# A change to a kernel

A Trainium2 kernel in raw Bass. Each change is traced through the code before it is run; then its result is given, and at the end why.

## The inputs

From the reference program:

~~~python
D_MODEL = 1024
BATCH = 1
SEQ = 256
DEPTH = 2
POOL_WINDOWS = (2, 4, 8, 16)
POOL_GROUP = 128
POOL_WIDTH = POOL_GROUP * len(POOL_WINDOWS)
ATTN_HEADS = 8
HEAD_DIM = 64
ATTN_WIDTH = ATTN_HEADS * HEAD_DIM
MOBA_BLOCK = 256
MOBA_TOPK = 3
Q_CHUNK = 64
RNN_BLOCKS = 10
RNN_BLOCK = 128
RNN_WIDTH = RNN_BLOCKS * RNN_BLOCK
RNN_CONV = 4
RG_C = 8.0
D_FF = 2816
FFN_CONV = 3
EPS = 1e-6
NEG_INF = -1e30
N_EVEN = (DEPTH + 1) // 2
N_ODD = DEPTH // 2
PLE_DIM = 256
Q_BLOCK = 128
MLA_HEADS = 8
MLA_Q_RANK = 256
MLA_KV_RANK = 128
MLA_NOPE = 64
MLA_ROPE = 32
MLA_V = 64
ROPE_THETA = 10000.0
DIFF_HEADS = 4
DIFF_QK = 64
DIFF_V = 128
WIN_HEADS = 8
WIN_KV_HEADS = 2
WIN_GROUP = WIN_HEADS // WIN_KV_HEADS
WIN_HEAD_DIM = 64
WINDOW = 128
N_ALIBI = DIFF_HEADS + WIN_HEADS
N_BRANCH = 3
BRANCH_WIDTH = 512
CONV_WIDTH = 3
IN_COLS = sum(IN_SPLITS)
_drawn_inputs = setup_inputs
def setup_inputs(seed=0):
    out = dict(first_inputs(seed))
    for name, value in second_inputs(seed + 1).items():
        if name != "x":
            out[name + "_2"] = value
    return out
def setup_inputs(seed=0):
    import zlib
    import numpy as np
    out = dict(_drawn_inputs(seed))
    spreads = {}
    factors = {'pa_q_gain': 4.505,
     'pa_k_gain': 4.939,
     'rg_b_a': 8.0,
     'rg_b_x': 8.0,
     'ffn_conv_b': 3.988,
     'g_q_lora_2': 8.0,
     'g_kv_lora_2': 8.0,
     'g_mla_q_2': 8.0,
     'g_mla_k_2': 8.0,
     'g_diff_q_2': 3.311,
     'g_diff_k_2': 3.445,
     'lam_q1_2': 9.197,
     'lam_q2_2': 8.0,
     'lam_k2_2': 5.05,
     'g_diff_out_2': 3.131,
     'g_win_q_2': 8.0,
     'g_win_k_2': 8.0,
     'conv_b_2': 5.702,
     'g_ple_2': 2.692,
     'g_ple_in_2': 7.198}
    for name, (base, spread) in spreads.items():
        noise = np.random.default_rng([zlib.crc32(name.encode()), seed]).standard_normal(out[name].shape)
        drawn = base * np.exp(spread * noise) if base else spread * noise
        out[name] = jnp.asarray(drawn.astype(out[name].dtype))
    for name, factor in factors.items():
        out[name] = (out[name] * factor).astype(out[name].dtype)
    return out
~~~

## The kernel

This version passes the check below. Parts that the changes do not touch are left out, as marked.

~~~python
from contextlib import ExitStack
import concourse.bass as bass
from concourse import mybir
ALU = mybir.AluOpType
ACT = mybir.ActivationFunctionType
AX = mybir.AxisListType
F32 = mybir.dt.float32
F32R = mybir.dt.float32r
I32 = mybir.dt.int32
P = 128
S = 256
D = 1024
DT = D // P
# ... lines 14 to 35 left out
def kind(stage):
    return stage.rstrip("01") if stage != "pa" else "pa"
# ... lines 38 to 58 left out
def build(nc, W, XT, CON, CON0, VEC, PW, RW, PE_T, POSR, POSC, LAM, OUT, stages=STAGES):
# ... lines 60 to 63 left out
    with ExitStack() as ctx:
# ... lines 65 to 68 left out
        bank = [ctx.enter_context(nc.psum_tensor(f"bank{i}", [P, 512], F32)) for i in range(8)]
# ... lines 70 to 75 left out
        sq = sb("sq", [P, DT, S])
# ... lines 77 to 92 left out
        ot = sb("ot", [P, 2, 512])
# ... lines 94 to 120 left out
        def v_(name, j=0, w=1):
            a, _ = vec_at[name]
            return vec[:, a + j:a + j + w]
        def pair(t, j):
            return t[:, 2 * j:2 * j + 2, :].rearrange("p a n -> p (a n)")
        names = """con_in gain_in vec_in pos_in pa_in pool_in rg_in pe_in out_done
# ... lines 127 to 132 left out
            s_done lp_done exp_done pt_done pt_ev pv_done o_ev od_free od_ss od_root
# ... lines 134 to 139 left out
        sems = {n: sem(n) for n in names}
# ... lines 141 to 162 left out
        hys = [s for s in used if kind(s) == "hy"]
        atts = [s for s in used if kind(s) in ("pa", "hy")]
# ... lines 165 to 170 left out
        def stored(n):
# ... lines 172 to 177 left out
            if "rg" in used and B["rg"] <= n < B["rg"] + UNITS["rg"]:
                return first + B["rg"] + RG_STORED.index(RG_ORDER[n - B["rg"]])
            for a in hys:
# ... lines 181 to 183 left out
        def scaled_before(s):
            return sum(SCALED[kind(a)] for a in used[:used.index(s)])
# ... lines 186 to 191 left out
        LAST = {"pa": [11], "ffn": [32], "rg": [14], "hf": [0, 33], "hy": [26, 28, 30, 34], "ple": [3]}
        gemms = [(s, j) for s in used for j in range(len(LAST[kind(s)]))]
        def ples_of(s):
            return ffs_hf.index(s)
        def acc_ready(eng, s, j, b):
            if b < 3:
                eng.wait_ge(sems["acc_done"], 3 * gemms.index((s, j)) + b + 1)
            else:
                eng.wait_ge(sems["w_used"], B[s] + LAST[kind(s)][j] + 1)
        def acc_free(eng, s, j, b):
            i = gemms.index((s, j))
            if i:
# ... lines 204 to 208 left out
                elif kind(ps) == "hy" and pj < 3:
                    eng.wait_ge(sems["br_up"], 12 * hys.index(ps) + 4 * pj + b + 1)
                elif kind(ps) == "ple":
                    eng.wait_ge(sems["ple_ev"], 4 * ples.index(ps) + b + 1)
                else:
                    eng.wait_ge(sems["x_up"], 4 * NORM[ps] + b + 1)
        PLAN = {
            "pa": dict(groups=8, parts=0, pairs=4, sets=1, maps=8, ogroups=2, opairs=2),
            "hy": dict(groups=30, parts=5, pairs=13, sets=3, maps=24, ogroups=8, opairs=6)}
        def total(s, what):
            n = 0
            for a in atts:
                if a == s:
                    break
# ... lines 223 to 231 stand in the diff
                eng.wait_ge(sems["w_used"], ub + e + 1)
            elif e in (7, 8, 10, 11, 12):
                eng.wait_ge(sems["grp_done"], total(s, "parts") + {7: 1, 8: 2, 10: 3, 11: 4, 12: 5}[e])
            else:
                eng.wait_ge(sems["w_used"], ub + {9: 7, 13: 8, 14: 9, 15: 10, 16: 11, 17: 12}.get(e, e - 5) + 1)
        def scale_no(s, e):
            es = [0, 1, 2, 3] if kind(s) == "pa" else [0, 1, 2, 3, 4, 5, 6, 14, 15]
            return scaled_before(s) + es.index(e) + 1 if e in es else None
        def att_maps(s):
            out = []
            if kind(s) == "pa":
                for h in range(8):
                    p = 64 * (h % 2)
                    out.append(dict(q=[(h // 2, p, 64)], k=[(4 + h // 2, p, 64)], dist="causal", slope=2.0 ** -(h + 1),
                                    v=("pa", h), g=h // 4, slot=h % 4, w=64, sink=None, col=h))
# ... lines 247 to 262 left out
        def value(v, kt):
            which, h = v
            o, w = {"pa": ((h // 4) * 512 + kt * 256 + (h % 4) * 64, 64),
# ... lines 266 to 273 left out
        TURNS = {"pa": {5: [0], 8: [1]}, "hy": {12: [0], 13: [1], 16: [2], 17: [3], 21: [4], 24: [5]}}
# ... lines 275 to 277 left out
        def use_no(s, what):
            n = total(s, "maps") + total(s, "opairs")
# ... lines 280 to 284 left out
        def ot_tiles(s, p):
            if kind(s) == "pa":
                return pair(hf, 2 + p)
            return pair(hf, p) if p < 4 else pair(qk, p - 4)
        cq = ot[:].rearrange("p a (b n) -> p (a b) n", b=2)
        block = ctx.enter_context(nc.Block())
        @block.sync
        def _(sp):
# ... lines 293 to 305 left out
            for n in range(NRAW, N_UNITS):
# ... lines 307 to 316 left out
                elif n == NRAW + 1:
                    sp.dma_start(pa_con, CON0).then_inc(sems["pa_in"], 16)
                    sp.dma_start(wide[:, 13:15].rearrange("p a n -> p (a n)"), PW).then_inc(sems["pool_in"], 16)
                elif n == NRAW + 2:
# ... lines 321 to 331 left out
        def _(act):
# ... lines 333 to 339 left out
            def after(n, i=None):
                if i is None:
                    while state["split"] <= min(n + 3, N_UNITS - 1):
                        split(state["split"])
                        state["split"] += 1
                else:
                    split(n + 3, i)
# ... lines 347 to 355 left out
            def norm(s, between=None):
# ... lines 357 to 373 left out
                for j in range(4):
                    nc.scalar.activation(pair(sq, j), pair(x, j), ACT.Square).then_inc(sems["sq_ready"], 1)
# ... lines 376 to 385 left out
            def ffn(s):
# ... lines 387 to 389 left out
                T = qk[:, 0:4, :]
# ... lines 391 to 453 left out
            def evacuate(s, e, dst, square=None, src=slice(0, 512)):
                c = scale_no(s, e)
                if c is None:
                    group_ready(act, s, e)
                else:
                    act.wait_ge(sems["scaled"], c)
                b = group_of(s, e)
                z = b[:, src]
                if len(dst.shape) == 3:
                    z = z.rearrange("p (a n) -> p a n", a=2)
                last = nc.scalar.activation(dst, z, ACT.Copy)
                if square is not None:
                    last = nc.scalar.activation(square, b[:, src], ACT.Square)
                last.then_inc(sems["in_ev"], 1)
# ... lines 468 to 475 left out
            def set_slot(s, k):
                q = total(s, "pairs") + k
                if k >= 4:
                    act.wait_ge(sems["hst_mm"], q - 3)
                return pair(sq, k % 4)
            def set_root(s, j, dim, count):
                act.wait_ge(sems["hst_mm"], total(s, "pairs") + count)
# ... lines 483 to 485 left out
            def turn(s, u):
# ... lines 487 to 491 left out
                elif kind(s) == "hy" and u[1] < 2:
                    nc.scalar.activation(ot_tiles(s, u[1]), src, ACT.Copy, scale=v_(f"g_dout{s[-1]}"))\
# ... lines 494 to 496 left out
            def softmax(s, i):
                m, n = att_maps(s)[i], total(s, "maps") + i
                act.wait_ge(sems["lp_done"], n + 1)
                for qt in range(2):
                    p = lg[:, i % 2, qt * S:(qt + 1) * S]
                    if m["dist"]:
                        src, sc = p, -1.0
                    else:
                        src, sc = bank[4 + i % 2][:, qt * S:(qt + 1) * S], 1.0
                    if m["sink"] is not None:
                        h = m["sink"]
                        nc.scalar.activation(esink[:, h, qt:qt + 1], v_(f"sink{s[-1]}", h), ACT.Exp,
                                             bias=nm[:, i, qt:qt + 1])
                    last = nc.scalar.activation(p, src, ACT.Exp, bias=nm[:, i, qt:qt + 1], scale=sc,
                                                accum_out=sums[:, m["col"], qt:qt + 1])
                last.then_inc(sems["exp_done"], 1)
# ... lines 513 to 520 left out
            def attention(s, fillers):
                n = PLAN[kind(s)]["maps"]
                for i in range(n + 1):
                    if kind(s) == "hy" and i == n - 2:
                        branch_input(s, 0)
                        branch_input(s, 1)
                    early = i % 2 == 1 and i < n and not att_maps(s)[i]["dist"]
                    if early:
                        softmax(s, i)
# ... lines 530 to 543 stand in the diff
            def to_h(s, src, j):
                nc.scalar.activation(pair(h_hi, j), pair(src, j), ACT.Copy).then_inc(sems["h2hi"], 1)
            def pa(s):
                ub = B[s]
                norm(s)
                for e in range(4):
                    after(ub + e)
                    evacuate(s, e, pair(qk, e), set_slot(s, e))
                set_root(s, 0, 64, 4)
                for e in (4, 5):
                    after(ub + e)
                    token_values(s, e, 512 * (e - 4)).then_inc(sems["in_ev"], 1)
                attention(s, {1: ub + 6, 3: ub + 7})
                act.wait_ge(sems["vec_in"], 16)
                for j in range(2):
                    act.wait_ge(sems["pm_done"], j + 1)
                    for t in range(2):
                        last = nc.scalar.activation(hf[:, 2 * j + t], bank[j][:, t * S:(t + 1) * S], ACT.Copy,
                                                    scale=v_("pool_scale", 2 * j + t))
# ... lines 563 to 575 left out
            def rg(s):
                norm(s)
                c0 = scaled_before(s)
                at = lambda u: B[s] + RG_ORDER.index(u)
                def scaled(u):
                    act.wait_ge(sems["scaled"], c0 + RG_SCALED.index(u) + 1)
# ... lines 582 to 585 left out
                def branch(k):
                    scaled(f"x{k}")
                    for t in range(2):
                        last = nc.scalar.activation(qk[:, t], bank[5][:, t * S:(t + 1) * S], ACT.Identity,
                                                    bias=v_("rgv", 16 * k + 8 * t + 4), scale=v_("rgv", 16 * k + 8 * t + 3))
                    last.then_inc(sems["rtx"], 1)
                after(at("g0"))
# ... lines 593 to 624 left out
                        gelu(k)
                        after(at("o3"))
            def hy(s):
                L, ub, c = hys.index(s), B[s], s[-1]
                norm(s)
                after(ub)
                evacuate(s, 0, ot[:, 0], pair(sq, 0))
                after(ub + 1)
# ... lines 633 to 639 stand in the diff
                                                 scale=1.0 / dim).then_inc(sems["crms"], 1)
                    evacuate(s, e, pair(qk, e - 2), set_slot(s, e - 2))
                act.wait_ge(sems["cf_done"], L + 1)
                nc.scalar.activation(y_hi[:, 0].rearrange("p a n -> p (a n)"), ot[:, 0], ACT.Copy)
                nc.scalar.activation(y_hi[:, 1, 0], ot[:, 1, 0:S], ACT.Copy).then_inc(sems["chi"], 1)
                sqs = lambda k: set_slot(s, k)
                set_root(s, 0, 64, 4)
                evacuate(s, 6, qk[:, 8:10].rearrange("p a n -> p (a n)"), sqs(4))
                after(ub + 6)
                evacuate(s, 7, qk[:, 13:15].rearrange("p a n -> p (a n)"), sqs(5))
                evacuate(s, 8, qk[:, 15:17].rearrange("p a n -> p (a n)"), sqs(6))
                after(ub + 7)
                evacuate(s, 9, qk[:, 17:19].rearrange("p a n -> p (a n)"), sqs(7))
                evacuate(s, 10, qk[:, 19:21].rearrange("p a n -> p (a n)"), sqs(8))
                evacuate(s, 11, qk[:, 21:23].rearrange("p a n -> p (a n)"), sqs(9))
                krs = sqs(10)
                nc.scalar.activation(krs[:, 0:S], cq[:, 3], ACT.Square).then_inc(sems["krsq"], 1)
                evacuate(s, 12, val[:, 1024:1536])
                evacuate(s, 13, val[:, 1536:2048])
# ... lines 659 to 661 left out
                evacuate(s, 14, qk[:, 10:12].rearrange("p a n -> p (a n)"), sqs(11))
# ... lines 663 to 665 left out
                b = bank[(total(s, "groups") + 15) % 2]
                nc.scalar.activation(qk[:, 12], b[:, 0:S], ACT.Copy)
                nc.scalar.activation(sqs(12)[:, 0:S], b[:, 0:S], ACT.Square).then_inc(sems["in_ev"], 1)
# ... lines 669 to 674 stand in the diff
                act.dma_start(val[:, 0:512], PE_T[int(c)]).then_inc(sems["pe_in"], 16)
                act.wait_ge(sems["in_ev"], total(s, "groups") + 30)
                for b in range(3):
# ... lines 678 to 686 left out
                for j in range(4):
                    act.wait_ge(sems["mg_up"], 4 * L + j + 1)
                    to_h(s, sq, j)
# ... lines 690 to 694 left out
            def ple(s):
                L, ub = ples.index(s), B[s]
                norm(s)
                after(ub + 1)
                i = used.index(s) + 1
# ... lines 700 to 706 left out
            def hf_(s):
                L = ples_of(s)
                def embedding():
                    for b in range(4):
                        acc_ready(act, s, 0, b)
                        for t in range(2):
                            nc.scalar.activation(wide[:, 2 * b + t], bank[b][:, t * S:(t + 1) * S], ACT.Copy,
                                                 scale=v_(f"g_ple{s[-1]}", 2 * b + t))
# ... lines 715 to 720 left out
            for s in used:
# ... lines 722 to 727 left out
                else:
                    {"pa": pa, "rg": rg, "hy": hy, "hf": hf_, "ple": ple}[k](s)
        @block.vector
        def _(dve):
# ... lines 732 to 738 left out
            def after(n, i=None):
                if i is None:
                    while state["split"] <= min(n + 3, N_UNITS - 1):
                        split(state["split"])
                        state["split"] += 1
                else:
                    split(n + 3, i)
            def low(s, j):
                dve.wait_ge(sems["hhi_done"], 4 * NORM[s] + j + 1)
                for t in (2 * j, 2 * j + 1):
                    last = V.scalar_tensor_tensor(out=h_lo[:, t], in0=x[:, t], scalar=v_(GAIN[s], t),
                                                  in1=h_hi[:, t].bitcast(F32), op0=ALU.mult, op1=ALU.subtract)
                last.then_inc(sems["h_ready"], 1)
            def onward(s, b):
                i = used.index(s) + 1
# ... lines 754 to 757 left out
            def norm(s, between=None):
# ... lines 759 to 775 left out
                V.tensor_tensor(pair(sq, 0), pair(sq, 0), pair(sq, 3), ALU.add).then_inc(sems["sq_sum"], 1)
# ... lines 777 to 791 left out
            def evacuate(s, e, dst):
                group_ready(dve, s, e)
                z = group_of(s, e)[:].rearrange("p (a n) -> p a n", a=2)
                V.tensor_tensor(dst, z, rinv.unsqueeze(1).broadcast_to([P, 2, S]), ALU.mult).then_inc(sems["in_ev"], 1)
# ... lines 796 to 808 left out
            def ffn(s):
# ... lines 810 to 812 left out
                T = qk[:, 0:4, :]
# ... lines 814 to 887 left out
            def geometry(part):
# ... lines 889 to 901 left out
                elif part == 1:
# ... lines 903 to 921 left out
            def set_scale(s, j):
                dve.wait_ge(sems["hroot"], total(s, "sets") + j + 1)
                V.reciprocal(hr[j], hr[j]).then_inc(sems["hr_ready"], 1)
            def head_norm(s, k, tiles, gains):
                q = total(s, "pairs") + k
                dve.wait_ge(sems["bc_done"], q + 1)
                for j, (t, g) in enumerate(zip(tiles, gains)):
                    last = V.scalar_tensor_tensor(out=qk[:, t], in0=qk[:, t], scalar=g,
                                                  in1=spread_bank(s, k)[:, j * S:(j + 1) * S], op0=ALU.mult, op1=ALU.mult)
                last.then_inc(sems["qk_done"], 1)
            def logits(s, i):
                m, n = att_maps(s)[i], total(s, "maps") + i
# ... lines 934 to 949 left out
            def outputs(s, g):
                K, ms = kind(s), att_maps(s)
                mine = sorted((m for m in ms if m["g"] == g), key=lambda m: m["col"])
                a, n, gg = mine[0]["col"], len(mine), total(s, "ogroups") + g
                dve.wait_ge(sems["pv_done"], gg + 1)
                if mine[0]["sink"] is not None:
                    h = mine[0]["sink"]
                    link(V.tensor_tensor(sums[:, a:a + n], sums[:, a:a + n], esink[:, h:h + n], ALU.add))
                link(V.reciprocal(rec[:, 0:n], sums[:, a:a + n]))
                O = bank[2 + gg % 2]
                pairs = total(s, "opairs")
                if K == "pa" or g >= 4:
                    p = g if K == "pa" else g - 2
                    if p >= 2:
                        dve.wait_ge(sems["pt_done"], use_no(s, ("pair", p - 2)) + 1)
                    src = O[:].rearrange("p (q h d) -> p q h d", q=2, h=4)
                    dst = ot[:, p % 2].rearrange("p (q h d) -> p q h d", q=2, h=4)
                    for q in range(2):
                        last = V.tensor_tensor(dst[:, q], src[:, q], rec[:, 0:4, q].unsqueeze(2).broadcast_to([P, 4, 64]),
                                               ALU.mult)
                    last.then_inc(sems["o_ev"], 1)
                    return
                h, L = g, hys.index(s)
                link(V.tensor_scalar(rec[:, 1], rec[:, 1], lamt[:, 8 + int(s[-1]):9 + int(s[-1])], None, ALU.mult))
                for q in range(2):
                    last = V.tensor_scalar(dtmp[:, q], O[:, q * S + 128:q * S + 256], rec[:, 1, q:q + 1], None, ALU.mult)
                link(last)
                od = ot[:, h // 2].rearrange("p (q h d) -> p q h d", q=2, h=2)[:, :, h % 2]
                for q in range(2):
                    last = V.scalar_tensor_tensor(out=od[:, q], in0=O[:, q * S:q * S + 128], scalar=rec[:, 0, q:q + 1],
                                                  in1=dtmp[:, q], op0=ALU.mult, op1=ALU.subtract)
                last.then_inc(sems["od_free"], 1)
                dve.wait_ge(sems["od_free"], 4 * L + h + 1)
                for q in range(2):
                    link(V.tensor_tensor(dtmp[:, q], od[:, q], od[:, q], ALU.mult))
                last = V.tensor_reduce(odss[:, h], dtmp, AX.X, ALU.add)
                if h == 3:
                    last.then_inc(sems["od_ss"], 1)
            def attention(s, fillers):
                n = PLAN[kind(s)]["maps"]
# ... lines 990 to 995 stand in the diff
                        logits(s, i + 1)
                    if i in fillers:
                        evacuate(s, *fillers[i][1:])
                    if i + 2 < n:
                        logits(s, i + 2)
                    if kind(s) == "hy" and i == 11:
                        L = hys.index(s)
# ... lines 1003 to 1005 left out
                        for p in range(2):
                            for q in range(2):
                                o = ot[:, p].rearrange("p (q h d) -> p q h d", q=2, h=2)[:, q]
                                last = V.tensor_tensor(o, o, odr[:, 2 * p:2 * p + 2, q].unsqueeze(2)
                                                       .broadcast_to([P, 2, 128]), ALU.mult)
                            last.then_inc(sems["o_ev"], 1)
                    for e in (i - 1, i):
                        if ended(s, e) is not None:
                            outputs(s, ended(s, e))
                    if i in fillers:
                        after(fillers[i][0])
            def pa(s):
# ... lines 1018 to 1023 left out
                for name, w, dim in [("pa_gain", 4, 64)] + [(f"{n}{L}", w, dim) for L in range(2) for n, w, dim in (
                        ("g_diff", 4, 64), ("g_win", 4, 64), ("g_mla", 6, 96))]:
                    last = V.tensor_scalar(v_(name, 0, w), v_(name, 0, w), dim ** -0.5, None, ALU.mult)
                link(last)
                set_scale(s, 0)
                for k in range(4):
                    head_norm(s, k, (2 * k, 2 * k + 1), (v_("pa_gain", 2 * k), v_("pa_gain", 2 * k + 1)))
# ... lines 1031 to 1036 left out
            def rg_constants():
# ... lines 1038 to 1049 left out
                V.tensor_scalar(rgh, v_("rgv", 0, 16 * RG_STEPS), 0.5, None, ALU.mult)
                V.tensor_scalar(cneg, t, -4.0, None, ALU.mult).then_inc(sems["rgc_ready"], 1)
            def rg(s):
                norm(s)
                at = lambda u: B[s] + RG_ORDER.index(u)
# ... lines 1055 to 1062 left out
                def conv(k):
                    dve.wait_ge(sems["rtx"], k + 1)
                    for sh in (1, 2, 3):
                        for t in range(2):
                            dst = qk[:, t, sh:S]
                            last = V.scalar_tensor_tensor(out=dst, in0=bank[5][:, t * S:(t + 1) * S - sh],
                                                          scalar=v_("rgv", 16 * k + 8 * t + 3 - sh), in1=dst, op0=ALU.mult,
# ... lines 1070 to 1097 left out
                after(at("g0"))
# ... lines 1099 to 1102 left out
                for k in range(RG_STEPS):
# ... lines 1104 to 1111 left out
                    elif k + 1 < RG_STEPS:
# ... lines 1113 to 1133 left out
            def low_merged(s, j):
                dve.wait_ge(sems["h2hi"], 4 * atts.index(s) + j + 1)
                V.tensor_tensor(pair(h_lo, j), pair(sq, j), pair(h_hi, j).bitcast(F32), ALU.subtract)\
                    .then_inc(sems["h2_ready"], 1)
            def hy(s):
                L, ub, c = hys.index(s), B[s], s[-1]
                norm(s)
                scale_group(s, 0)
                V.tensor_scalar(nsink, v_(f"sink{c}", 0, 8), -1.0, None, ALU.mult)
                after(ub)
                scale_group(s, 1)
                after(ub + 1)
                for e in range(2, 7):
# ... lines 1147 to 1154 stand in the diff
                            last = V.scalar_tensor_tensor(out=cq[:, t], in0=cq[:, t],
                                                          scalar=v_(f"g_cq{c}", t) if j == 0 else v_(f"g_ckv{c}"),
                                                          in1=crs[:, j], op0=ALU.mult, op1=ALU.mult)
                        if j:
                            last.then_inc(sems["cf_done"], 1)
                            V.tensor_scalar(crs[:, 2], cq[:, 3], v_(f"g_krope{c}"), None, ALU.mult)\
# ... lines 1161 to 1163 left out
                for k in range(4):
                    head_norm(s, k, (2 * k, 2 * k + 1), (v_(f"g_diff{c}", 2 * k), v_(f"g_diff{c}", 2 * k + 1)))
# ... lines 1166 to 1172 left out
                gm = lambda t: v_(f"g_mla{c}", t)
                head_norm(s, 4, (17, 18), (gm(4), gm(5)))
                head_norm(s, 5, (13, 14), (gm(0), gm(1)))
                head_norm(s, 6, (15, 16), (gm(2), gm(3)))
                head_norm(s, 7, (19, 20), (gm(6), gm(7)))
                scale_group(s, 15)
                after(ub + 10)
                head_norm(s, 8, (21, 22), (gm(8), gm(9)))
                dve.wait_ge(sems["bc_done"], total(s, "pairs") + 10)
                dve.wait_ge(sems["kro_done"], 2 * L + 2)
                V.tensor_tensor(qk[:, 23:25], crs[:, 2:3].broadcast_to([P, 2, S]),
                                spread_bank(s, 9)[:].rearrange("p (a n) -> p a n", a=2), ALU.mult)\
                    .then_inc(sems["qk_done"], 1)
# ... lines 1186 to 1203 stand in the diff
                            if b == 2:
                                last.then_inc(sems["mg_up"], 1)
                                if j:
                                    low_merged(s, j - 1)
                            elif j == 3:
# ... lines 1209 to 1215 left out
            def ple(s):
                L, ub = ples.index(s), B[s]
                norm(s)
                after(ub + 1)
                i = used.index(s) + 1
# ... lines 1221 to 1231 left out
            for s in used:
# ... lines 1233 to 1236 left out
                else:
                    {"pa": pa, "rg": rg, "hy": hy, "ple": ple}[k](s)
        @block.gpsimd
        def _(pool):
# ... lines 1241 to 1244 left out
            def ffn(s):
                f = ffs.index(s)
# ... lines 1247 to 1253 left out
            def to_h(s, src):
                a = atts.index(s)
# ... lines 1256 to 1258 left out
            def pooling(s):
                pool.wait_ge(sems["in_ev"], total(s, "groups") + 8)
# ... lines 1261 to 1277 left out
            if "pa" in used:
# ... lines 1279 to 1281 left out
            for s in used:
                k = kind(s)
                if k == "pa":
                    pooling(s)
                    to_h(s, hf)
                elif k in ("ffn", "hf"):
                    ffn(s)
                elif k == "rg":
# ... lines 1290 to 1292 left out
                elif k == "hy":
                    L = hys.index(s)
                    pool.wait_ge(sems["chi"], L + 1)
                    low(y_lo[:, 0].rearrange("p a n -> p (a n)"), ot[:, 0], y_hi[:, 0].rearrange("p a n -> p (a n)"))
                    low(y_lo[:, 1, 0], ot[:, 1, 0:S], y_hi[:, 1, 0]).then_inc(sems["c_ready"], 1)
# ... lines 1298 to 1305 left out
        def _(pe):
            T = nc.tensor
            ones = c_("ones")
            def three(out, w, a, start, stop, **kw):
                T.matmul(out, w[0], a[0], start=start, stop=False, **kw)
                T.matmul(out, w[0], a[1], start=False, stop=False, **kw)
                return T.matmul(out, w[1], a[0], start=False, stop=stop, **kw)
# ... lines 1313 to 1337 left out
            def normed(s):
                k = NORM[s]
                if k == 0:
                    pe.wait_ge(sems["con_in"], 16)
                pe.wait_ge(sems["sq_sum"], k + 1)
                for t in range(2):
                    m = T.matmul(bank[6][:, 0:S], ones, sq[:, t], start=t == 0, stop=t == 1)
                if s in atts:
                    for kt in range(2):
                        for t in range(2):
                            m = T.matmul(bank[6][:, S + kt:S + kt + 1], sq[:, t, kt * P:(kt + 1) * P], ones[:, 0:1],
                                         start=t == 0, stop=t == 1)
                m.then_inc(sems["st_done"], 1)
# ... lines 1351 to 1358 stand in the diff
                        last = three(bank[m // 2][:, (m % 2) * S:(m % 2 + 1) * S], cols(n, k * 1024 + m * 128, 128),
                                     act_parts[k], begin and m % 2 == 0 and k == 0, end and k == 1, skip_group_check=True)
                    if end and m in (1, 3, 5):
                        last.then_inc(sems["acc_done"], 1)
                last.then_inc(sems["w_used"], 1)
# ... lines 1364 to 1376 left out
            def y_parts(slot):
                return [(y_hi[:, slot, k], y_lo[:, slot, k]) for k in range(2)]
            def h_parts(j):
                return [(h_hi[:, 2 * j + k], h_lo[:, 2 * j + k]) for k in range(2)]
            def ffn(s):
                f, ub, causal = ffs.index(s), ff_base(s), kind(s) == "ffn"
                def step(s0, i=None):
# ... lines 1384 to 1386 left out
                    if s0:
                        unit(u, i)
                        if s0 >= 2:
                            if causal:
                                pe.wait_ge(sems["cvu"], plus(FF_STEPS * causals.index(s) + s0 - 1, i, 2))
# ... lines 1392 to 1395 left out
                    else:
                        first_unit(s, ba)
                        if causal:
                            normed(s)
# ... lines 1400 to 1402 left out
                    elif s0 == 1:
                        pe.wait_ge(sems["rms_done"], NORM[s] + 1)
                    column_tile(u + 1, 0, bb[:, 0:S])
                    if not causal and s0 == 0:
                        normed(s)
                        embedding_sum(s)
                    column_tile(u + 1, 1, bb[:, S:2 * S]).then_inc(sems["w_used"], 1)
                    if s0 and s0 < FF_STEPS - 2:
                        pe.wait_ge(sems["ffy"], done(0))
                        onto(s, 0 if causal else 1, u + 2, y_parts(0), s0 == 1, False, i)
                if not causal:
                    pe.wait_ge(sems["pe_ready"], ples_of(s) + 1)
                    onto(s, 0, B[s], y_parts(1), True, True)
# ... lines 1416 to 1422 left out
                for s0 in range(FF_STEPS - 3, FF_STEPS):
                    pe.wait_ge(sems["ffy"], FF_STEPS * f + s0 + 1)
                    onto(s, 0 if causal else 1, ub + 22 + s0, y_parts(y_slot(s0)), False, s0 == FF_STEPS - 1)
            def embedding_sum(s):
                pe.wait_ge(sems["est_sum"], ples_of(s) + 1)
                for t in range(2):
                    m = T.matmul(bank[3][:, 0:S], ones, wide[:, 8 + t], start=t == 0, stop=t == 1)
                m.then_inc(sems["est_done"], 1)
# ... lines 1431 to 1442 stand in the diff
                b = group_bank(s, e)
                token_tile(n, 0, 0, 256, b[:, 0:S])
                token_tile(n, 1, 0, 256, b[:, S:2 * S]).then_inc(sems["w_used"], 1)
            def set_stat(s, half, k, pairs, group, before=None):
                if group is not None:
                    pe.wait_ge(sems["in_ev"], total(s, "groups") + group + 1)
                if before:
                    pe.wait_ge(sems[before[0]], before[1])
                for a in range(2):
                    for p, picks in enumerate(pairs):
                        if a < len(picks):
                            (sel, g, first_), t = picks[a]
                            m = T.matmul(bank[6][32 * g:32 * g + 32, half * S:(half + 1) * S], sel, sq[:, (2 * (k + p) + t) % 8],
                                         start=first_, stop=True, skip_group_check=True)
                m.then_inc(sems["hst_mm"], len(pairs))
            def heads(t):
                a = con_at["heads"][0] + 2 - 2 * (t % 2)
                return con[:, a:a + 32], t // 2, t % 2 == 0
            def two(t):
                return [(heads(t), 0), (heads(t + 1), 1)]
# ... lines 1463 to 1469 stand in the diff
                        if a + n < 2:
                            continue
                        o = a + n - 2
                        rows = slice(16 * t, 16 * t + 32)
                        m = T.matmul(spread_bank(s, k + p)[:, o * S:(o + 1) * S], c_("spread")[rows, o * P:(o + 1) * P], hr[j][rows],
# ... lines 1475 to 1477 left out
            def broadcast_ropes(s, j, k, half):
                q = total(s, "pairs") + k
                pe.wait_ge(sems["hr_ready"], total(s, "sets") + j + 1)
                pe.wait_ge(sems["qk_done"], q - 3)
                rows = slice(64 * half, 64 * half + 64)
                for o in range(2):
                    m = T.matmul(spread_bank(s, k)[:, o * S:(o + 1) * S], c_("rspread")[rows, o * P:(o + 1) * P], hr[j][rows],
                                 start=True, stop=True)
                m.then_inc(sems["bc_done"], 1)
            def scores(s, i):
                ms = att_maps(s)
                for j in (i - 2, i - 1):
                    if j >= 0:
                        pe.wait_ge(sems["lp_done" if ms[j]["dist"] else "exp_done"], total(s, "maps") + j + 1)
                n = len(ms[i]["q"])
                for qt in range(2):
                    for a in range(n):
                        for m, b in ((ms[i], bank[4]), (ms[i + 1], bank[5])):
                            (tq, p, w), (tk, _, _) = m["q"][a], m["k"][a]
                            last = T.matmul(b[:, qt * S:(qt + 1) * S], qk[p:p + w, tq, qt * P:(qt + 1) * P],
                                            qk[p:p + w, tk], start=a == 0, stop=a == n - 1)
                            if qt and a == n - 1:
                                last.then_inc(sems["s_done"], 1)
            def transposed(s, u):
# ... lines 1502 to 1505 left out
                if u[0] == "map":
                    pe.wait_ge(sems["exp_done"], total(s, "maps") + u[1] + 1)
                    src = lg[:, u[1] % 2]
                else:
                    pe.wait_ge(sems["o_ev"], total(s, "opairs") + u[1] + 1)
                    src = ot[:, u[1] % 2]
                for qt in range(2):
                    for kt in range(2):
                        m = T.transpose(b[:, kt * S + qt * P:kt * S + qt * P + P], src[:, qt * S + kt * P:qt * S + kt * P + P],
                                        c_("ident"))
                m.then_inc(sems["pt_done"], 1)
            def outputs(s, i):
                m = att_maps(s)[i]
                g = total(s, "ogroups") + m["g"]
                if kind(s) == "hy" and i == 0:
                    pe.wait_ge(sems["in_ev"], total(s, "groups") + 18)
                if m["slot"] == 0 and m["g"] >= 2:
                    if kind(s) == "hy" and m["g"] - 2 < 4:
                        pe.wait_ge(sems["od_free"], 4 * hys.index(s) + m["g"] - 1)
                    else:
                        pe.wait_ge(sems["o_ev"], total(s, "opairs") + m["g"] - 2 - 2 + 1)
                pe.wait_ge(sems["pt_ev"], use_no(s, ("map", i)) + 1)
                b = bank[2 + g % 2]
                for qt in range(2):
                    o = b[:, qt * S + m["slot"] * m["w"]:qt * S + (m["slot"] + 1) * m["w"]]
                    for kt in range(2):
                        last = T.matmul(o, pt[:, i % 2, kt * S + qt * P:kt * S + qt * P + P], value(m["v"], kt),
                                        start=kt == 0, stop=kt == 1)
                if ended(s, i) is not None:
# ... lines 1535 to 1550 stand in the diff
            def half_units(s, n0, e0, count):
                def fill(i):
                    if i >= 2 * count:
# ... lines 1554 to 1562 left out
            def pa(s):
                ub = B[s]
                first_unit(s, bank[0])
                feature_unit(s, ub + 1, 1)
                normed(s)
                for e in range(2, 4):
                    feature_unit(s, ub + e, e)
# ... lines 1570 to 1578 left out
                pe.wait_ge(sems["qk_done"], total(s, "pairs") + 4)
                pe.wait_ge(sems["in_ev"], total(s, "groups") + 6)
# ... lines 1581 to 1583 left out
                for g in range(4):
                    m = T.matmul(bank[g // 2][:, (g % 2) * S:(g % 2 + 1) * S],
# ... lines 1586 to 1590 left out
                for j in range(4):
                    pe.wait_ge(sems["h2_ready"], 4 * atts.index(s) + j + 1)
                    onto(s, 0, ub + 8 + j, h_parts(j), j == 0, j == 3)
            def rg(s):
                rw = wide[:, 0:10].rearrange("p a n -> p (a n)")
                c0 = scaled_before(s)
                at = lambda u: B[s] + RG_ORDER.index(u)
# ... lines 1598 to 1601 left out
                def gate(k):
                    if k == 0:
                        first_unit(s, bank[4])
                        normed(s)
                        return
                    pe.wait_ge(sems["scaled"], c0 + RG_SCALED.index(f"g{k - 1}") + 1)
# ... lines 1608 to 1612 left out
                def gates(k):
# ... lines 1614 to 1618 left out
                    for w in range(4):
                        m = T.matmul(bank[6 + w // 2][:, (w % 2) * S:(w % 2 + 1) * S],
                                     rw[:, (4 * k + w) * P:(4 * k + w + 1) * P], qk[:, w % 2], start=True, stop=True)
                    m.then_inc(sems["rmm"], 1)
                def second(k):
                    pe.wait_ge(sems["ry_ready"], k + 1)
                    onto(s, 0, at(f"o{k}"), y_parts(k % 2), k == 0, k == RG_STEPS - 1)
# ... lines 1626 to 1645 left out
            def hy(s):
                L, ub = hys.index(s), B[s]
                g0, hp, ns = total(s, "groups"), total(s, "pairs"), total(s, "sets")
# ... lines 1649 to 1662 stand in the diff
                def latent_group(e):
                    b = group_bank(s, e)
                    for t in range(2):
# ... lines 1666 to 1695 left out
                feature_unit(s, ub + 9, 14)
# ... lines 1697 to 1705 left out
                pe.wait_ge(sems["qk_done"], hp + 5)
                for t in range(2):
                    m = T.matmul(bank[7][:, t * S:(t + 1) * S], c_("perm"), qk[:, 17 + t], start=True, stop=True)
# ... lines 1709 to 1713 left out
                set_stat(s, 1, 12, [two(4)[:1]], 15)
                token_tile(ub + 11, 1, 0, 256, b[:, S:2 * S]).then_inc(sems["w_used"], 1)
                unit(ub + 12)
# ... lines 1717 to 1724 stand in the diff
                        p = 2 * b + j
# ... lines 1726 to 1733 stand in the diff
                for j in range(4):
                    pe.wait_ge(sems["h2_ready"], 4 * atts.index(s) + j + 1)
                    onto(s, 3, ub + 31 + j, h_parts(j), j == 0, j == 3)
            def ple(s):
# ... lines 1738 to 1744 stand in the diff
                k = kind(s)
                if k in ("ffn", "hf"):
                    ffn(s)
                else:
                    {"pa": pa, "rg": rg, "hy": hy, "ple": ple}[k](s)
def const_table():
# ... lines 1751 to 1759 left out
    put("ones", np.ones((P, P)))
# ... lines 1761 to 1783 left out
    sc = np.ones((16, 3))
# ... lines 1785 to 1791 left out
def kernel(**a):
# ... lines 1793 to 1865 left out
    def tiles(v):
# ... lines 1867 to 1915 left out
~~~

## The check

Each version is built for the chip and then run in the instruction-level simulator with its race detector on. The run must end, and the outputs must be finite and agree with the reference within bounds. A version can fail by a data race, a semaphore race, a deadlock, NaN or inf, wrong values, a read of memory that it has not written, or a refusal by the build. The simulator fills memory that was never written with NaN and refuses most reads of bytes that still belong to an earlier tile. The race detector takes semaphore waits and drains, with what follows from them, as order. Queue order serves between TensorE's matmuls and transposes, except in the row-tile case below; on another engine it does not order a compute instruction's write after an earlier compute instruction's read, whatever the distance. It also counts as data races, when nothing orders them, two engines on one PSUM bank and 32-partition quadrant, reads included; two matmuls from different row tiles of one tiling mode into one bank and quadrant; and two Pool instructions in which different Q7 cores both read or both write the same 16 partitions, the cores being counted from each operand's start partition. A wait on an engine's compute instruction covers its earlier compute instructions. Most reads of SBUF or PSUM bytes last written under another tensor's name are refused, padding included.

## Change 1, to the kernel above

~~~diff
--- before.py
+++ after.py
@@ -223,9 +223,13 @@
                 n += PLAN[kind(a)][what]
             return n
         def spread_bank(s, k):
+            if kind(s) == "hy" and k >= 10:
+                return bank[(2, 3, 7)[k - 10]]
             return bank[2 + (total(s, "pairs") + k) % 4]
+        def group_turns(s):
+            return 4 if kind(s) == "pa" else 10
         def group_of(s, e):
-            return bank[e] if e < 4 else bank[(total(s, "groups") + e) % 2]
+            return bank[e % 4] if e < group_turns(s) else bank[(total(s, "groups") + e) % 2]
         def group_ready(eng, s, e):
             ub = B[s]
             if kind(s) == "pa" or e <= 6:
@@ -530,14 +534,17 @@
                     if i:
                         for u in uses(s, i - 1):
                             turn(s, u)
-                    if i < n and not early:
+                    if i < n and not early and (i or kind(s) == "pa"):
                         softmax(s, i)
-                    if i in fillers:
-                        after(fillers[i])
                     if kind(s) == "hy" and i == 9:
                         act.wait_ge(sems["od_ss"], hys.index(s) + 1)
                         nc.scalar.activation(odr[:], odss[:], ACT.Sqrt, bias=eps, scale=1.0 / 128)\
                             .then_inc(sems["od_root"], 1)
+                    held = (9, n - 1) if kind(s) == "hy" else ()
+                    if i in fillers and i not in held:
+                        after(fillers[i])
+                    if i - 1 in held:
+                        after(fillers[i - 1])
                 if kind(s) == "pa":
                     for u in uses(s, n):
                         turn(s, u)
@@ -633,7 +640,7 @@
                 evacuate(s, 1, ot[:, 1], pair(sq, 1))
                 for e in (2, 3, 4, 5):
                     after(ub + e)
-                    if e == 2:
+                    if e == 3:
                         act.wait_ge(sems["cst_done"], 2 * L + 2)
                         for j, (dim, w) in enumerate(((256, 0), (128, 1))):
                             nc.scalar.activation(crs[:, j], bank[6][:, j * S:(j + 1) * S], ACT.Sqrt, bias=eps,
@@ -669,6 +676,7 @@
                 set_root(s, 2, 64, 13)
                 after(ub + 11)
                 token_values(s, 16, 0).then_inc(sems["in_ev"], 1)
+                softmax(s, 0)
                 token_values(s, 17, 512).then_inc(sems["in_ev"], 1)
                 after(ub + 12)
                 attention(s, {2 * j + 1: ub + 13 + j for j in range(12)})
@@ -990,6 +998,10 @@
                 logits(s, 0)
                 logits(s, 1)
                 if kind(s) == "hy":
+                    gw = lambda t: v_(f"g_win{s[-1]}", t)
+                    head_norm(s, 10, (8, 9), (gw(0), gw(1)))
+                    head_norm(s, 11, (10, 11), (gw(2), gw(3)))
+                    head_norm(s, 12, (12,), (gw(4),))
                     after(B[s] + 12)
                 for i in range(1, n, 2):
                     if i + 1 < n:
@@ -1147,8 +1159,8 @@
                     scale_group(s, e)
                     if e < 6:
                         after(ub + e)
-                    if e in (2, 3):
-                        j, tiles = ((0, (0, 1)), (1, (2,)))[e - 2]
+                    if e in (3, 4):
+                        j, tiles = ((0, (0, 1)), (1, (2,)))[e - 3]
                         dve.wait_ge(sems["crms"], 2 * L + j + 1)
                         link(V.reciprocal(crs[:, j], crs[:, j]))
                         for t in tiles:
@@ -1186,18 +1198,17 @@
                 rotate(qk[:, 17:19], 2, bank[7], 2 * L + 1).then_inc(sems["rope_done"], 1)
                 set_scale(s, 2)
                 after(ub + 11)
-                gw = lambda t: v_(f"g_win{c}", t)
-                head_norm(s, 10, (8, 9), (gw(0), gw(1)))
-                head_norm(s, 11, (10, 11), (gw(2), gw(3)))
-                head_norm(s, 12, (12,), (gw(4),))
                 attention(s, {2 * j + 1: (ub + 13 + j, 18 + j, wide[:, 2 * j:2 * j + 2]) for j in range(12)})
                 for b in range(3):
                     dve.wait_ge(sems["sig_done"], 3 * L + b + 1)
-                    after(ub + 25 + 2 * b)
+                    if b < 2:
+                        after(ub + 25 + 2 * b)
                     for j in range(4):
                         acc_ready(dve, s, b, j)
                         g = pair(wide, 4 * b + j)
                         V.tensor_tensor(g if b else pair(sq, j), g, bank[j][:], ALU.mult).then_inc(sems["br_up"], 1)
+                        if b == 2 and j == 3:
+                            after(ub + 29)
                         if b:
                             dve.wait_ge(sems["br_up"], 12 * L + 4 * b + j + 1)
                             last = V.tensor_tensor(pair(sq, j), pair(sq, j), g, ALU.add)
@@ -1351,8 +1362,8 @@
             def onto(s, j, n, act_parts, begin, end, i=None, free=True, between=None):
                 unit(n, i)
                 for m in range(8):
-                    if between and m == 4:
-                        between()
+                    if between and m in between:
+                        between[m]()
                     if begin and m % 2 == 0 and free:
                         acc_free(pe, s, j, m // 2)
                     for k in range(2):
@@ -1431,12 +1442,14 @@
             def group_bank(s, e):
                 g = total(s, "groups") + e
                 if e >= 4:
-                    pe.wait_ge(sems["in_ev"], g - 3 if e < 6 else g - 1)
+                    pe.wait_ge(sems["in_ev"], g - 3 if e < group_turns(s) or e < 6 else g - 1)
                 return group_of(s, e)
-            def feature_unit(s, n, e):
+            def feature_unit(s, n, e, between=None):
                 unit(n)
                 b = group_bank(s, e)
                 column_tile(n, 0, b[:, 0:S])
+                if between:
+                    between()
                 column_tile(n, 1, b[:, S:2 * S]).then_inc(sems["w_used"], 1)
             def token_unit(s, n, e):
                 unit(n)
@@ -1463,7 +1476,10 @@
             def broadcast(s, j, k, pairs):
                 q = total(s, "pairs") + k
                 pe.wait_ge(sems["hr_ready"], total(s, "sets") + j + 1)
-                if q + len(pairs) > 4:
+                if kind(s) == "hy" and k >= 10:
+                    pe.wait_ge(sems["qk_done"], q)
+                    pe.wait_ge(sems["rope_done"], hys.index(s) + 1)
+                elif q + len(pairs) > 4:
                     pe.wait_ge(sems["qk_done"], q + len(pairs) - 4)
                 for a in range(2):
                     for p, (t, n) in enumerate(pairs):
@@ -1535,16 +1551,17 @@
                     last.then_inc(sems["pv_done"], 1)
             def attention(s, fill):
                 n = PLAN[kind(s)]["maps"]
-                scores(s, 0)
+                if kind(s) == "pa":
+                    scores(s, 0)
                 for i in range(n + 1):
                     if i % 2 and i + 1 < n:
                         scores(s, i + 1)
                     if i < n:
                         fill(i)
-                    if i:
+                    if i and (kind(s) == "pa" or i < n):
                         outputs(s, i - 1)
                     if kind(s) == "hy" and i == 0:
-                        pe.wait_ge(sems["rope_done"], hys.index(s) + 1)
+                        pe.wait_ge(sems["qk_done"], total(s, "pairs") + 13)
                     if kind(s) == "pa" or i < n:
                         for u in uses(s, i):
                             transposed(s, u)
@@ -1649,14 +1666,14 @@
                 first_unit(s, bank[0])
                 feature_unit(s, ub + 1, 1)
                 normed(s)
+                def latent_sums():
+                    pe.wait_ge(sems["in_ev"], g0 + 2)
+                    for t in range(2):
+                        m = T.matmul(bank[6][:, 0:S], ones, sq[:, t], start=t == 0, stop=t == 1)
+                    m.then_inc(sems["cst_done"], 1)
+                    T.matmul(bank[6][:, S:2 * S], ones, sq[:, 2], start=True, stop=True).then_inc(sems["cst_done"], 1)
                 for e in range(2, 7):
-                    feature_unit(s, ub + e, e)
-                    if e == 2:
-                        pe.wait_ge(sems["in_ev"], g0 + 2)
-                        for t in range(2):
-                            m = T.matmul(bank[6][:, 0:S], ones, sq[:, t], start=t == 0, stop=t == 1)
-                        m.then_inc(sems["cst_done"], 1)
-                        T.matmul(bank[6][:, S:2 * S], ones, sq[:, 2], start=True, stop=True).then_inc(sems["cst_done"], 1)
+                    feature_unit(s, ub + e, e, latent_sums if e == 3 else None)
                 set_stat(s, 0, 0, [two(2 * k) for k in range(4)], 5, ("crms", 2 * L + 2))
                 pe.wait_ge(sems["kro_done"], 2 * L + 1)
                 T.matmul(bank[7][:, 0:S], c_("perm"), crs[:, 2], start=True, stop=True).then_inc(sems["rope_mm"], 1)
@@ -1717,8 +1734,8 @@
                 b = group_bank(s, 17)
                 token_tile(ub + 12, 0, 0, 256, b[:, 0:S])
                 broadcast(s, 2, 10, [(0, 2), (2, 2), (4, 1)])
+                scores(s, 0)
                 token_tile(ub + 12, 1, 0, 256, b[:, S:2 * S]).then_inc(sems["w_used"], 1)
-                pe.wait_ge(sems["qk_done"], hp + 13)
                 attention(s, half_units(s, ub + 13, 18, 12))
                 for b in range(3):
                     for j in range(2):
@@ -1726,8 +1743,10 @@
                         pe.wait_ge(sems["b_ready"], 6 * L + p + 1)
                         if p == 0:
                             pe.wait_ge(sems["in_ev"], g0 + 30)
-                            onto(s, b, ub + 25, y_parts(0), True, False,
-                                 between=lambda: pe.wait_ge(sems["o_ev"], total(s, "opairs") + 6))
+                            onto(s, b, ub + 25, y_parts(0), True, False, between={
+                                2: lambda: outputs(s, 23),
+                                4: lambda: pe.wait_ge(sems["o_ev"], total(s, "opairs") + 5),
+                                6: lambda: pe.wait_ge(sems["o_ev"], total(s, "opairs") + 6)})
                             transposed(s, ("pair", 5))
                         else:
                             onto(s, b, ub + 25 + p, y_parts(p % 2), j == 0, j == 1)
@@ -1738,7 +1757,7 @@
                 ub = B[s]
                 for j in range(2):
                     pe.wait_ge(sems["h_ready"], 4 * NORM[s] + j + 1)
-                    onto(s, 0, ub + j, h_parts(j), j == 0, False, between=(lambda: normed(s)) if j else None)
+                    onto(s, 0, ub + j, h_parts(j), j == 0, False, between={4: lambda: normed(s)} if j else None)
                 pe.wait_ge(sems["h_ready"], 4 * NORM[s] + 4)
                 onto_last_two(s, 0, ub + 2, [h_parts(2), h_parts(3)])
             for s in used:
~~~

### Trace

1. The diff, in order.
 - `spread_bank`: hy pairs 10 to 12 go to banks 2, 3, 7.
 - `group_turns`/`group_of`: hy groups 0 to 9 rotate over banks 0 to 3.
 - ACT `attention`: hy `softmax(s, 0)` moves out, and `after` for i = 9 and 23 runs one trip later.
 - ACT `hy`: the `cst_done` wait and the two `crms` roots move from e == 2 to e == 3. `softmax(s, 0)` goes between `token_values` 16 and 17.
 - DVE `attention`/`hy`: `head_norm` 10 to 12 follow logits 0 and 1. The `crms` scaling moves to e = 3, 4. `after(ub + 29)` moves to b = 2, j = 3.
 - PE: `onto` takes a dict of callbacks. `group_bank` and `broadcast` change waits; `feature_unit` takes a callback. `scores(s, 0)` and `outputs(s, 23)` move. The sums over `sq` become `latent_sums`, run inside unit e = 3. `ple` uses the dict form.

2. Spread banks 2, 3, 7. `broadcast` for k = 10 waits `qk_done` >= q, that is ten pairs of this stage, and `rope_done` >= L + 1. The first covers earlier spread readers. The second covers the DVE `rotate(qk[:, 17:19], 2, bank[7], ...)`. The next PE user of banks 2, 3 or 7 inside attention comes after `pe.wait_ge(sems["qk_done"], total(s, "pairs") + 13)` at i == 0. Bank 7 and the first output banks are therefore free of those readers.

3. Group rotation. With pa in front, `total(s, "groups")` is 8 for the first hy and 38 for the second, both even. e = 4 to 9 take banks 0, 1, 2, 3, 0, 1, each waiting `in_ev` >= g - 3, so group e - 4 has left the bank. e = 10 takes bank 0 and waits g0 + 9, so group 8 has left. The group sequence agrees with itself.
 Does group 6 in bank 2 or group 7 in bank 3 meet spreads 0 to 3, which use banks 2 to 5? That rests on the place of the first `broadcast` among the latent groups, and those PE lines are left out. This stays open.

4. `scores(s, 0)` before the second half of group 17. It writes banks 4 and 5, last used by spreads 0 to 9. The preceding `broadcast` already waited for those ten readers. DVE logits 0 and 1 need only these scores before the head norms 10 to 12, whose `bc_done` was issued earlier. ACT's `softmax(s, 0)` needs `lp_done` from DVE, and nothing printed makes DVE wait there on `token_values` 17. No cycle appears.

5. `outputs(s, 23)` at m = 2. `pt_ev` for map 23 comes from ACT's turn in trip 24, after `transposed` at i = 23. DVE evacuates group 29 before it waits for this output, so `in_ev` g0 + 30 can be met. At m = 4 bank 2 waits for five `o_ev`, which covers g = 6. At m = 6 bank 3 waits for six, which covers g = 7. With 2 or 10 earlier ogroups the parity holds.

6. Deferred `after`. Filler 9 is ub + 17 and splits ub + 20, first needed at fill(14); ACT reaches it at i = 10. Filler 23 splits ub + 27, and PE's first later unit is ub + 25, already covered by `after(ub + 22)`. DVE's `after(ub + 29)` precedes the last merge, while units 29 and 30 are split once `after(ub + 27)` has run. No starvation is visible.

7. The latent sums. Before the change ACT, on the trip e == 2, ran `act.wait_ge(sems["cst_done"], 2 * L + 2)` ahead of `evacuate(s, e, pair(qk, e - 2), set_slot(s, e - 2))`. Did that wait protect anything besides bank 6?
 The latent squares are written by `evacuate(s, 0, ot[:, 0], pair(sq, 0))` and `evacuate(s, 1, ot[:, 1], pair(sq, 1))`. They sit in sq tiles 0, 1 and 2, which `latent_sums` reads as `sq[:, t]` for t = 0, 1 and as `sq[:, 2]`.
 `set_slot(s, 0)` has k = 0, skips its `hst_mm` wait and returns `pair(sq, 0)`, that is sq tiles 0 and 1. The square of group 2 therefore overwrites what the sums read.

8. Hand run of e = 2 with L = 0 and g0 = 8. PE finishes `feature_unit(s, ub + 2, 2)`, and `w_used` reaches ub + 3. DVE may then scale group 2, since `scale_group(s, 2)` precedes the moved `crms` block, and `scaled` rises. ACT's `evacuate(s, 2, ...)` waits only for that `scaled` count. It copies bank 2 to qk, then writes the Square into sq[:, 0:2].
 PE goes on with unit ub + 3, `column_tile(n, 0, ...)`, then `latent_sums`: `pe.wait_ge(sems["in_ev"], 10)`, and matmuls reading sq[:, 0] and sq[:, 1].
 The wait for 10 covers evacuations 0 and 1 only. ACT's `cst_done` wait now stands on trip 3, after the write.

9. Could another edge order the pair? For read before write, the signal after the sums is `cst_done`, or `w_used` ub + 4 of unit 3. ACT's group 2 evacuation needs neither: its scale waits on unit ub + 2 alone. For write before read, PE would need `in_ev` 11, or a split of ub + 3 issued after the evacuation. `after(ub)` already splits through ub + 3, and group 3 takes no `in_ev` wait because `if e >= 4` is false. No printed edge orders it either way. ACT and PE are different engines, which the Trainium skill's architecture page describes as independent and synchronized only through semaphores.

10. The other square tile. Evacuation 3 writes `pair(sq, 1)`, which holds sq[:, 2], on trip 3 after the `cst_done` wait for 2L + 2. That access is ordered behind both sums, so only slot 0 is exposed.

11. Weighing. The write of sq tiles 0 and 1 by ACT against PE's read in `latent_sums` is unordered on every schedule, in each hy stage. If the write lands first the latent norm is also wrong, but the race detector should report the pair first. The spread-bank question of step 3 is only possible. Forecast: a data race on `sq`.

Verdict before the run: it fails with a data race (chance of passing: 4 in 100).

### Result

The version failed with a data race.

~~~text
RaceCondition: Single-core race (core 0)
WRITE(sq) without proper synchronization with prior op READ(sq) which is PE instruction #4779, but this WRITE is only synchronized with PE instructions through #4754.
Prior Instruction I-9639 :  PE Matmult wait:S[in_ev]>=10 out=[dt.float32@bank6_set:[[512, 128], [1, 256]]] in=[dt.float32@sq_set:[[2048, 128], [1, 256]], dt.float32@con_set+128:[[1507, 128], [1, 128]]] start_tensor_calc=True stop_tensor_calc=False tile_size=(128, 128) tile_position=(0, 0) 
Current Instruction I-1516 : ACT Activation out=[dt.float32@sq_set:[[2048, 128], [1, 512]]] in=[dt.float32@bank2_set:[[512, 128], [1, 512]], 0, 1, 0] func=ActivationFunctionType.Square  update:S[in_ev]++1
~~~

## Trying a fix

Steps 7 to 9 found this fault: I-1516 is the `Square` of group 2 from `bank2`, written through `set_slot(s, 0)`, and PE #4779 is the first `latent_sums` matmul, behind `in_ev` >= 10. Separate `sq` tiles keep the sums inside unit e = 3.

~~~diff
--- before.py
+++ after.py
@@ -636,7 +636,7 @@
                 norm(s)
                 after(ub)
-                evacuate(s, 0, ot[:, 0], pair(sq, 0))
+                evacuate(s, 0, ot[:, 0], pair(sq, 2))
                 after(ub + 1)
-                evacuate(s, 1, ot[:, 1], pair(sq, 1))
+                evacuate(s, 1, ot[:, 1], pair(sq, 3))
                 for e in (2, 3, 4, 5):
                     after(ub + e)
@@ -1670,7 +1670,7 @@
                     pe.wait_ge(sems["in_ev"], g0 + 2)
                     for t in range(2):
-                        m = T.matmul(bank[6][:, 0:S], ones, sq[:, t], start=t == 0, stop=t == 1)
+                        m = T.matmul(bank[6][:, 0:S], ones, sq[:, 4 + t], start=t == 0, stop=t == 1)
                     m.then_inc(sems["cst_done"], 1)
-                    T.matmul(bank[6][:, S:2 * S], ones, sq[:, 2], start=True, stop=True).then_inc(sems["cst_done"], 1)
+                    T.matmul(bank[6][:, S:2 * S], ones, sq[:, 6], start=True, stop=True).then_inc(sems["cst_done"], 1)
                 for e in range(2, 7):
                     feature_unit(s, ub + e, e, latent_sums if e == 3 else None)
~~~

The sums now read sq tiles 4, 5 and 6. Groups 2 and 3 write tiles 0 to 3; groups 4 and 5 reach tiles 4 to 7 only after ACT's `cst_done` wait on trip 3. The norm's earlier uses of those tiles likely precede `scaled`. No count changes. The main risk is a fault hidden so far: groups 6 and 7 in banks 2 and 3 against spreads 0 to 3, whose broadcast lines are left out. Chance of passing: 66 in 100.

The patched version passed the check.

The run confirms that tiles 4, 5 and 6 for the latent squares close the fault; the patched version was not run on a chip. It is a cure: no wait is added, and the sums stay inside unit e = 3, so no part of the change is given up. That the norm's earlier uses precede `scaled` was a guess at left-out lines.

## Why change 1 failed

The Trainium skill's architecture page gives the rule: engines run in parallel and synchronize only through semaphores. A tile may be written again only after a signal that its last reader on another engine has finished. `set_slot` gives such a wait from k = 4 on.

Before the change, ACT's `cst_done` wait on trip e == 2 stood ahead of the write and gave slot 0 that order. A chip could be harmed, because the latent sums could take group 2's squares (not run).

The trace in hindsight. The forecast of a data race on `sq` was right. Steps 7 and 8 decided it: the moved wait had also guarded `pair(sq, 0)`. Step 9 then closed both directions, and step 10 showed that the wait on trip 3 still guards slot 1.

Step 3's doubt over banks 2 and 3 rested on left-out `broadcast` calls. The patched version keeps those bank lines and passed, so the check does not object to them; that says nothing certain about the chip. Step 5 leaned on `uses`, step 6 on the left-out body of `half_units`, and steps 8 and 9 on the left-out body of `scale_group`.

To carry over. When a change moves a semaphore wait to a later loop trip, list every buffer that the instructions between the old and new places read or write, and check that each access which the wait had ordered is still ordered without it.
